# A change to a kernel

A Trainium2 kernel in Tile. Each change is traced through the code before it is run; then its result is given, and at the end why.

## The inputs

From the reference program:

~~~python
D_MODEL = 2048
BATCH = 1
SEQ = 256
DEPTH = 1
CTX_LEN = 256
GRID_W = 64
MIX_W = 2 * D_MODEL
SSD_W = MIX_W // 2
SSD_HEADS = 32
SSD_HEAD_DIM = SSD_W // SSD_HEADS
SSD_GROUPS = 8
SSD_STATE = 128
SSD_CHUNK = 128
CONV_W = 5
MLP_W = MIX_W - SSD_W
MLP_GROUPS = 16
MLP_GROUP_DIM = MLP_W // MLP_GROUPS
MLP_CHUNK = 128
GN = SSD_GROUPS * SSD_STATE
XBC_W = SSD_W + 2 * GN
DT_W = 2 * SSD_HEADS
IN_W = XBC_W + DT_W + SSD_W + 3 * MLP_W
EPS = 1e-6
kernel_name = "hybrid_ssd_chunkmlp_prefix_dit"
_drawn_inputs = setup_inputs
def setup_inputs(seed: int = 0) -> dict:
    key = jax.random.key(seed)
    ks = jax.random.split(key, 20)
    D = D_MODEL
    nrm = jax.random.normal
    x = nrm(ks[0], (BATCH, SEQ, D), jnp.float32)
    c = nrm(ks[1], (BATCH, D), jnp.float32)
    ctx = nrm(ks[2], (BATCH, CTX_LEN, D), jnp.float32)
    c_ctx = nrm(ks[3], (D,), jnp.float32)
    w_ada = nrm(ks[4], (DEPTH, D, 3 * D), jnp.float32) * (0.5 * D ** -0.5)
    b_ada = 0.01 * nrm(ks[5], (DEPTH, 3 * D), jnp.float32)
    g_pre = 1.0 + 0.05 * nrm(ks[6], (DEPTH, D), jnp.float32)
    g_post = 1.0 + 0.05 * nrm(ks[7], (DEPTH, D), jnp.float32)
    w_in = nrm(ks[8], (DEPTH, D, IN_W), jnp.float32) * D ** -0.5
    conv_w = nrm(ks[9], (DEPTH, CONV_W, XBC_W), jnp.float32) * CONV_W ** -0.5
    conv_b = 0.01 * nrm(ks[10], (DEPTH, XBC_W), jnp.float32)
    u_dt = jax.random.uniform(ks[11], (DEPTH, 2, SSD_HEADS), jnp.float32)
    dt0 = jnp.exp(u_dt * (np.log(0.1) - np.log(0.001)) + np.log(0.001))
    dt_bias = dt0 + jnp.log(-jnp.expm1(-dt0))
    a_log = jnp.log(jax.random.uniform(ks[12], (DEPTH, 2, SSD_HEADS), jnp.float32, 1.0, 16.0))
    d_skip = 1.0 + 0.1 * nrm(ks[13], (DEPTH, SSD_HEADS), jnp.float32)
    g_ssd = 1.0 + 0.05 * nrm(ks[14], (DEPTH, SSD_W), jnp.float32)
    g_v = 1.0 + 0.05 * nrm(ks[15], (DEPTH, MLP_W), jnp.float32)
    w_s = nrm(ks[16], (DEPTH, MLP_GROUPS, MLP_CHUNK, MLP_CHUNK), jnp.float32) * (0.5 * MLP_CHUNK ** -0.5)
    b_s = 1.0 + 0.05 * nrm(ks[17], (DEPTH, MLP_GROUPS, MLP_CHUNK), jnp.float32)
    g_mlp = 1.0 + 0.05 * nrm(ks[18], (DEPTH, MLP_W), jnp.float32)
    w_out = nrm(ks[19], (DEPTH, MIX_W, D), jnp.float32) * MIX_W ** -0.5
    return {"x": x, "c": c, "ctx": ctx, "c_ctx": c_ctx, "w_ada": w_ada, "b_ada": b_ada,
            "g_pre": g_pre, "g_post": g_post, "w_in": w_in, "conv_w": conv_w, "conv_b": conv_b,
            "dt_bias": dt_bias, "a_log": a_log, "d_skip": d_skip, "g_ssd": g_ssd, "g_v": g_v,
            "w_s": w_s, "b_s": b_s, "g_mlp": g_mlp, "w_out": w_out}
def setup_inputs(seed=0):
    import zlib
    import numpy as np
    out = dict(_drawn_inputs(seed))
    spreads = {}
    factors = {'ctx': 5.583,
     'c_ctx': 5.269,
     'b_ada': 4.933,
     'g_post': 3.74,
     'conv_b': 8.0,
     'd_skip': 5.914,
     'g_ssd': 5.385,
     'g_v': 8.0,
     'b_s': 6.198,
     'g_mlp': 5.461}
    for name, (base, spread) in spreads.items():
        noise = np.random.default_rng([zlib.crc32(name.encode()), seed]).standard_normal(out[name].shape)
        drawn = base * np.exp(spread * noise) if base else spread * noise
        out[name] = __import__('jax').numpy.asarray(drawn.astype(out[name].dtype))
    for name, factor in factors.items():
        out[name] = (out[name] * factor).astype(out[name].dtype)
    return out
~~~

## The kernel

This version passes the check below. Parts that the changes do not touch are left out, as marked.

~~~python
from contextlib import ExitStack
import concourse.bass as bass
import concourse.tile as tile
from concourse import mybir
from concourse.masks import make_identity
from concourse._compat import with_exitstack
F32 = mybir.dt.float32
F32R = mybir.dt.float32r
BF16 = mybir.dt.bfloat16
AF = mybir.ActivationFunctionType
ALU = mybir.AluOpType
PSUM = bass.MemoryType.PSUM
P = 128
D = 2048
KT = D // P
TOK = 512
EPS = 1e-6
NGRP = 8
FIRST = (0, 1, 2, 3, 12, 13, 15)
REST = tuple(i for i in range(32) if i not in FIRST)
NST = len(FIRST)
WST = 64 + NST * P
WH = 64 + 3 * P
NSING = 4
KD = 12
XROW = ((3, 4, 5), (6, 7, 8), (9, 10), (11, 12), (13,), (14, 15))
LAST = (-1, 4, 5, 0, 1, 2, 3, 6)
WSSD = (0, 1, 2, 3, 4, 12, 5, 6, 13, 7, 8, 14, 9, 10, 15, 11)
C_BADA, C_GPRE, C_GSSD, C_GMLP, C_BS, C_CW, C_CB, NPC = 0, 48, 64, 80, 96, 112, 272, 304
def _tile_order():
    order = []
    for g in range(NGRP):
        order += [2 * g, 2 * g + 1, 16 + g, 24 + g]
    return order
@with_exitstack
def tile_hybrid_ssd_mlp(
    ctx: ExitStack,
    tc: tile.TileContext,
    xch: bass.AP,
    xtok: bass.AP,
    ccols: bass.AP,
    crow: bass.AP,
    wada: bass.AP,
    pcols: bass.AP,
# ... lines 45 to 54 left out
):
    nc = tc.nc
    ORDER = _tile_order()
    def mkpool(**kw):
        return tc.tile_pool(reuse_waits="tile", **kw)
    cpool = ctx.enter_context(mkpool(name="cpool", bufs=1))
    hpool = ctx.enter_context(mkpool(name="hpool", bufs=1))
    wp = {}
    def load_raw(src, name):
        raw = wp["raw"].tile([P, 2048], F32, tag="raw", name=name)
        nc.sync.dma_start(raw, src)
        return raw
    def split(raw, n, name):
        hi = wp["spl"].tile([P, n], F32R, tag="hi", name=f"hi_{name}")
        lo = wp["spl"].tile([P, n], F32R, tag="lo", name=f"lo_{name}")
        nc.scalar.copy(hi, raw)
        nc.vector.tensor_tensor(lo, raw, hi.bitcast(F32), op=ALU.subtract)
        return hi, lo
    ypad = ctx.enter_context(mkpool(name="ypad", bufs=1, side="right"))
    ypad.tile([P, 120], F32, name="ypad")
    ypool = ctx.enter_context(mkpool(name="ypool", bufs=1, side="right"))
    y = ypool.tile([P, 2, D], F32, tag="big16", name="y")
    st = ExitStack()
    stx = st.enter_context(mkpool(name="stx", bufs=1, side="right"))
    wp["spl"] = st.enter_context(mkpool(name="spl0", bufs=3, side="right"))
    st2 = st.enter_context(mkpool(name="st2", bufs=2, side="right"))
    st3 = st.enter_context(mkpool(name="st3", bufs=3, side="right"))
    stp = st.enter_context(mkpool(name="stp", bufs=1, side="right"))
    wp["raw"] = st.enter_context(mkpool(name="raw0", bufs=6, side="right"))
    pc = cpool.tile([P, NPC], F32, name="pc")
    nc.scalar.dma_start(pc, pcols)
    dtc = stp.tile([P, 64], F32, name="dtc")
    ident = cpool.tile([P, P], F32, name="ident")
    make_identity(nc, ident)
    ones = cpool.tile([P, P], F32, name="ones")
    nc.vector.memset(ones, 1.0)
    def tri(pool, name, sgn, strict):
        t = pool.tile([P, P], F32, name=name)
        nc.gpsimd.memset(t, 1.0)
        nc.gpsimd.affine_select(
            out=t, in_=t, pattern=[[sgn, P]], compare_op=ALU.is_gt if strict else ALU.is_ge,
            fill=0.0, base=0, channel_multiplier=-sgn,
        )
        return t
    tri_le = tri(cpool, "tri_le", 1, False)
    tri_ge = tri(cpool, "tri_ge", -1, False)
    tri_lt = tri(cpool, "tri_lt", 1, True)
    tri_gt = tri(cpool, "tri_gt", -1, True)
    dsk = cpool.tile([P, 32], F32, name="dsk")
    hab = stp.tile([P, KT, 2, 2], F32, name="hab")
    bab = stp.tile([P, KT, 2], F32, name="bab")
    nc.vector.tensor_scalar(bab[:, :, 0], pc[:, C_BADA + 16 : C_BADA + 32], 1.0, None, op0=ALU.add)
    nc.vector.tensor_copy(bab[:, :, 1], pc[:, C_BADA : C_BADA + 16])
    gate = cpool.tile([P, 48], F32, name="gate")
    nc.gpsimd.memset(gate, 0.0)
    cpool.tile([P, 64], F32, name="cpad")
    hhi = [hpool.tile([P, TOK], F32R, name=f"hhi{k}") for k in range(KT)]
    hlo = [hpool.tile([P, TOK], F32R, name=f"hlo{k}") for k in range(KT)]
    def mm3(ps, whi, wlo, k, start, stop, lat_only=False):
        s = slice(256, 512) if lat_only else slice(0, 512)
        nc.tensor.matmul(ps, lhsT=whi, rhs=hhi[k][:, s], start=start, stop=False)
        nc.tensor.matmul(ps, lhsT=whi, rhs=hlo[k][:, s], start=False, stop=False)
        nc.tensor.matmul(ps, lhsT=wlo, rhs=hhi[k][:, s], start=False, stop=stop)
    def bc(ap, axis, n):
        u = ap.unsqueeze(axis)
        shp = list(u.shape)
        shp[axis] = n
        return u.to_broadcast(shp)
    def yseg(j):
        return y[:, j // 4, (j % 4) * 512 : (j % 4 + 1) * 512]
    zq = (yseg(2), yseg(3), yseg(7)[:, 0:256])
    zdt = yseg(1)
    slot = (1, 2, 0, 3)
    zt, e = yseg(5)[:, 0:256], yseg(5)[:, 256:512]
    s1, pl = yseg(6)[:, 0:256], yseg(6)[:, 256:512]
    s2 = yseg(4)[:, 0:256]
    at = y[:, 0, 256:512].rearrange("p (t h) -> p t h", t=4)
    fold = yseg(7)[:, 256:320]
    A = yseg(7)[:, 320:384]
    nc.vector.tensor_reduce(fold, ident.rearrange("p (g m) -> p m g", g=2), axis=mybir.AxisListType.X, op=ALU.add)
    acp = ctx.enter_context(mkpool(name="acp", bufs=2, space=PSUM))
    sps = ctx.enter_context(mkpool(name="sps", bufs=6, space=PSUM))
    def spt(shape, name):
        return sps.tile(shape, F32, tag="s", name=name)
    xT = stx.tile([P, KT, TOK], F32, name="xT")
    epsc = stp.tile([P, 1], F32, name="epsc")
    nc.vector.memset(epsc, EPS)
    sc = stp.tile([P, KT, 32], F32, name="sc")
    nc.vector.memset(sc, 0.0)
    sc2 = stp.tile([P, KT, 2], F32, name="sc2")
    nc.sync.dma_start(sc2, ccols)
    crw = wp["raw"].tile([P, 2048], F32, tag="raw", name="crw")[0:1, 0:1024].rearrange("o (v k) -> o v k", v=2)
    nc.sync.dma_start(crw, crow[:, KD * P :].unsqueeze(0))
    cb, cbj = (yseg(2), yseg(3)), yseg(0)
    part = {}
    sel = stp.tile([P, 4, 32], F32, name="sel")
    nc.vector.tensor_reduce(sel[:, 0], ident.rearrange("p (g m) -> p m g", g=4), axis=mybir.AxisListType.X, op=ALU.add)
    nc.vector.tensor_copy(sel[:, 1:4], bc(sel[:, 0], 1, 3))
    ada_raw = {}
    UNITS = [(kt,) for kt in range(NSING)] + [(m, m + 1) for m in range(NSING, KT, 2)]
    def ada_place(ci):
        if ci < 2 * NSING:
            return ci // 2, 64, 8 * (ci % 2), 8
        return (ci - 2 * NSING) // 4 + NSING, 128, 4 * (ci % 4 - 1), 4
    def ada_load(*cs):
        for ci in cs:
            ada_raw[ci] = load_raw(wada[ci], f"ada_{ci}")
    ada_ps = {}
    def ada_rows(c):
        u, k0 = c // 2, 8 * (c % 2)
        if k0 == 0:
            ada_ps[u] = spt([P, 512], f"psada{u}")
        ps = ada_ps[u]
        raw = ada_raw.pop(c)
        for kk in range(8):
            g = kk % 4
            nc.tensor.matmul(ps[32 * g : 32 * g + 32, 0:256], lhsT=sc[:, k0 + kk, :], rhs=raw[:, kk * 256 : (kk + 1) * 256],
                             start=k0 == 0 and kk < 4, stop=k0 > 0 and kk >= 4)
    def ada_keep(u):
        cp = st2.tile([P, 256], F32, tag="cp", name=f"adac{u}")
        nc.vector.tensor_copy(cp, ada_ps[u][:, 0:256])
        ada_ps[u] = cp, ada_ps[u][:, 256:260]
    def ada_sum(u):
        cp, pt = ada_ps[u]
        for q in range(2):
            nc.tensor.matmul(pt[:, 2 * q : 2 * q + 2], lhsT=cp[:, q * P : (q + 1) * P], rhs=sel[:, 0, 0:2],
                             start=True, stop=True)
    def ada_one(u):
        pt = ada_ps.pop(u)[1]
        for q in range(2):
            nc.scalar.activation(hab[:, u, q, :], pt[:, 2 * q : 2 * q + 2], AF.Identity, bias=bab[:, u, q : q + 1])
    def ada_mm(ci):
        u, n, k0, nk = ada_place(ci)
        if k0 == 0:
            ada_ps[u] = spt([P, 512], f"psada{u}")
        ps = ada_ps[u]
        raw = ada_raw.pop(ci)
        for kk in range(nk):
            k = k0 + kk
            for g in range(4):
                o = (kk * 4 + g) * n
                nc.tensor.matmul(ps[32 * g : 32 * g + 32, 0:n], lhsT=sc[:, k, :], rhs=raw[:, o : o + n],
                                 start=k == 0, stop=k == (KT if u < NSING else KD) - 1)
    def ada_part(u, i):
        q, v = divmod(i, 2)
        if i == 0:
            part[u] = ada_raw.pop(4 * u - 2 * NSING), st2.tile([P, 4, 2], F32, tag="part", name=f"part{u}")
        raw, acc = part[u]
        nc.vector.scalar_tensor_tensor(cbj, raw[:, q * 512 : (q + 1) * 512], 1.0, cb[v], op0=ALU.mult, op1=ALU.mult,
                                       accum_out=acc[:, q, v : v + 1])
    def ada_bias(u):
        acc = part[u][1]
        m = UNITS[u][0]
        nc.vector.tensor_tensor(acc, acc, bc(bab[:, m : m + 2].rearrange("p k q -> p (k q)"), 2, 2), op=ALU.add)
    def ada_fin(u):
        ps = ada_ps.pop(u)
        n = 64 * len(UNITS[u])
        tr = st2.tile([P, 128], F32, tag="row", name=f"adat{u}")
        nc.vector.transpose(tr[:, 0:n], ps[:, 0:n])
        m = UNITS[u][0]
        b = part.pop(u)[1] if u in part else bc(bab[:, m], 2, 2)
        nc.vector.tensor_tensor(hab[:, m : m + n // 64].rearrange("p k q v -> p (k q) v"),
                                tr[:, 0:n].rearrange("p (q r) -> p q r", r=32)[:, :, 0:2], b, op=ALU.add)
    ET = mybir.EngineType
# ... lines 219 to 221 left out
    def wst_load(kt):
        w = st3.tile([P, WST], F32, tag="wst", name=f"wst{kt}")
        nc.sync.dma_start(w, wst[kt])
        wraw[kt] = w
    for t in range(4):
        nc.sync.dma_start(xT[:, 4 * t : 4 * t + 4, :].rearrange("p k t -> p (k t)"), xch[t])
    ada_load(0)
    def ada_load2(c):
        ada_raw[c] = raw = wp["raw"].tile([P, 2048], F32, tag="raw", name=f"ada_{c}")
        for hf in range(2):
            nc.sync.dma_start(raw[:, hf * 1024 : (hf + 1) * 1024], wada[c][:, hf * 1024 : (hf + 1) * 1024])
    ada_load2(1)
    wraw[0] = st3.tile([P, WST], F32, tag="wst", name="wst0")
    for a, b in ((0, WH), (WH, WST)):
        nc.sync.dma_start(wraw[0][:, a:b], wst[0][:, a:b])
    ada_load(2)
    ada_load2(3)
    wst_load(1)
    ada_load(4, 5)
    nc.scalar.activation(sc[:, :, 0:2], sc2, AF.Silu)
    nc.scalar.activation(crw, crw, AF.Silu)
    nc.scalar.activation(sc2[:, 0, 0:1], epsc, AF.Sqrt)
    psw = spt([P, 512], "psw")
    def warm(*ns):
        for n in ns:
            nc.tensor.matmul(psw[:, 0:n], lhsT=ones, rhs=ones[:, 0:1].to_broadcast([P, n]), start=True, stop=True)
    warm(512, 512, 512)
    for v in range(2):
        pcv = acp.tile([P, 512], F32, tag="acc", name=f"pscb{v}")
        nc.tensor.matmul(pcv, lhsT=ones[0:1, :], rhs=crw[:, v], start=True, stop=True)
        nc.scalar.copy(cb[v], pcv)
    pss = spt([P, TOK], "pss")
    for k in range(KT):
        sq = yseg((1, 6, 0, 4, 5)[k % 5])
        if k % 2:
            nc.vector.tensor_tensor(sq, xT[:, k, :], xT[:, k, :], op=ALU.mult)
        else:
            nc.scalar.activation(sq, xT[:, k, :], AF.Square)
        g = k % 4
        nc.tensor.matmul(pss[32 * g : 32 * g + 32, :], lhsT=ones[:, 0:32], rhs=sq, start=k < 4, stop=k >= KT - 4)
        if g == 3:
            warm(512)
            if k < 12:
                warm(256)
    rb, ss4 = yseg(4), yseg(5)
    nc.vector.transpose(ss4, pss)
    psb = spt([P, KT], "psb")
    nc.tensor.matmul(psb, lhsT=sel.rearrange("p g m -> p (g m)"), rhs=ss4.rearrange("p (b i) -> p b i", i=32)[:, :, 0],
                     start=True, stop=True)
    rc = stp.tile([P, KT], F32, name="rc")
    nc.scalar.activation(rc, psb, AF.Sqrt, bias=epsc, scale=1.0 / D)
    nc.vector.reciprocal(rc, rc)
    nc.vector.tensor_copy(ss4.rearrange("p (b i) -> p b i", i=32), bc(rc, 2, 32))
    nc.vector.transpose(rb, ss4)
    ada_mm(0)
    ada_mm(1)
    warm(512, 512)
    psdt = spt([P, TOK], "psdt")
    psx = []
    for i in range(6):
        psx.append(spt([P, 512], f"psx{i}") if i < 4 else acp.tile([P, 512], F32, tag="acc", name=f"psx{i}"))
    psx.append(psx[3][:, 256:512])
    psx[3] = psx[3][:, 0:256]
    sp0 = {}
    def split_hi(kt, a=0, b=WST):
        if a == 0:
            sp0[kt] = (wp["spl"].tile([P, WST + 64], F32R, tag="hi", name=f"hi_st{kt}"),
                       wp["spl"].tile([P, WST - 64], F32R, tag="lo", name=f"lo_st{kt}"))
        nc.scalar.copy(sp0[kt][0][:, 64 + a : 64 + b], wraw[kt][:, a:b])
    def split_dt(kt):
        hi = sp0[kt][0]
        nc.vector.tensor_tensor(hi[:, 0:64], wraw[kt][:, 0:64], hi[:, 64:P].bitcast(F32), op=ALU.subtract)
    def split_lo(kt, a=64, b=WST):
        hi, lo = sp0[kt]
        nc.vector.tensor_tensor(lo[:, a - 64 : b - 64], wraw[kt][:, a:b], hi[:, 64 + a : 64 + b].bitcast(F32), op=ALU.subtract)
    def scale_x(kt):
        nc.vector.scalar_tensor_tensor(xT[:, kt, :], xT[:, kt, :], pc[:, C_GPRE + kt : C_GPRE + kt + 1], rb,
                                       op0=ALU.mult, op1=ALU.mult)
    def make_h(kt):
        sl = (slice(256, 512), slice(0, 256))
        for t in (hhi[kt], xT[:, kt, :]):
            for v, s in enumerate(sl):
                nc.scalar.activation(t[:, s], xT[:, kt, s], AF.Identity, bias=hab[:, kt, 1, v : v + 1],
                                     scale=hab[:, kt, 0, v : v + 1])
    def make_hl(kt):
        nc.vector.tensor_tensor(hlo[kt], xT[:, kt, :], hhi[kt].bitcast(F32), op=ALU.subtract)
    def dt_tok():
        nc.scalar.copy(zdt, psdt)
        ps = spt([P, 4, 64], "pstok")
        for t in range(4):
            nc.tensor.matmul(ps[:, slot[t], :], lhsT=zdt[:, t * P : (t + 1) * P], rhs=fold, start=True, stop=True)
        nc.vector.tensor_tensor(zt.rearrange("p (t h) -> p t h", t=4), ps, bc(dtc, 1, 4), op=ALU.add)
    def row_steps(kt):
        m = [("m", i) for i in range(-1, NST)]
        if kt == KT - 1:
            out_ = [("m", i) for i in LAST]
            out_.insert(3, ("t", 0))
            for i in range(2):
                out_.insert(out_.index(("m", 4 + i)) + 1, ("z", i))
            return out_
        n = kt + 1
        c_, d_, l_, h_, e_ = [(w, n) for w in ("c", "d", "l", "h", "e")]
        m0 = [("m", -1), ("p", 0), ("p", 1), ("p", 2), ("w", 0), ("q", 0), ("q", 1), ("q", 2)]
        m1 = [("m", i) for i in range(3, NST)]
        u = (n - NSING) // 2 + NSING
        x = [("x", k) for k in XROW[kt]] if kt < len(XROW) else []
        p = 4 * u - 2 * NSING
        if n < NSING:
            r = [("r", 2 * n), ("r", 2 * n + 1)]
            q = 8 if n == 1 else 6
            v = [("v", (NSING, i)) for i in range(4)] if n == NSING - 1 else []
            return (m0[:q] + r + [c_, ("k", n), d_, ("l1", n)] + m1[:1] + [("g", n), ("o", n), h_, ("l2", n)] + x[:1]
                    + [e_] + x[1:] + v + m0[q:] + m1[1:])
        if kt % 2 == 0:
            v = [("v", (u + 1, i)) for i in range(4)] if n + 1 < KT else []
            return [e_, c_, d_, l_] + v + x + m0 + m1
        v = [("v", (u, i)) for i in range(4, 8)] + [("b", u)]
        a = [("a", c) for c in range(p + 1, p + 4)]
        t = v + [("f", u), h_, d_, l_, e_] + x + [("h", n + 1)]
        if n == NSING:
            return m0[:5] + a[:2] + m0[5:] + m1[:1] + a[2:] + [c_] + t + m1[1:]
        return a[:1] + m0 + a[1:] + [c_] + t + m1
    STEPS = {"a": ada_mm, "f": ada_fin, "v": lambda ui: ada_part(*ui), "b": ada_bias, "r": ada_rows, "x": scale_x, "e": make_hl, "k": ada_keep, "g": ada_sum, "o": ada_one,
             "h": make_h, "c": split_hi, "d": split_dt, "l": split_lo,
             "l1": lambda n: split_lo(n, 64, WH), "l2": lambda n: split_lo(n, WH)}
    def dt_mm(kt, low):
        nc.tensor.matmul(psdt, lhsT=sp0[kt][0][:, 0:P], rhs=(hhi, hlo)[low][kt], start=kt == 0 and not low,
                         stop=kt == KT - 1 and bool(low))
    def step(kt, what, i):
        if what in STEPS:
            STEPS[what](i)
# ... lines 353 to 385 left out
    for kt in range(KT):
        cs = (2 * kt + 6, 2 * kt + 7) if kt + 3 < KT else ()
        if kt < NSING - 2:
            wst_load(kt + 2)
        ada_load(*cs)
        if NSING - 2 <= kt < KT - 2:
            wst_load(kt + 2)
        if kt == 5:
            nc.sync.dma_start(dtc, dtp[0:1].partition_broadcast(P))
            nc.sync.dma_start(A, dtp[1:2].partition_broadcast(P))
            nc.sync.dma_start(dsk, dskip.partition_broadcast(P))
        for what, i in row_steps(kt):
            step(kt, what, i)
    st.close()
    wp["raw"] = ctx.enter_context(mkpool(name="rawp", bufs=4))
    wp["spl"] = ctx.enter_context(mkpool(name="splp", bufs=4))
    cvs = ExitStack()
    drp = ctx.enter_context(mkpool(name="drp", bufs=1, space=bass.MemoryType.DRAM))
# ... lines 404 to 412 left out
    def load_to(n):
        while pos[0] < min(n, len(stream)):
            raws[pos[0]] = load_raw(stream[pos[0]], f"w{pos[0]}")
            pos[0] += 1
    def raw_half(u):
        load_to(u // 2 + 3)
        return raws[u // 2][:, (u % 2) * 1024 : (u % 2 + 1) * 1024]
    def split_hi(u):
        raw = raw_half(u)
        hi = wp["spl"].tile([P, 1024], F32R, tag="hi", name=f"hi_w{u}")
        nc.scalar.copy(hi, raw)
        halves[u] = (hi, None)
    def split_lo(u):
        hi = halves[u][0]
        lo = wp["spl"].tile([P, 1024], F32R, tag="lo", name=f"lo_w{u}")
        nc.vector.tensor_tensor(lo, raw_half(u), hi.bitcast(F32), op=ALU.subtract)
        halves[u] = (hi, lo)
    def split_to(n):
        while pos[1] < min(n, 2 * len(stream)):
            u = pos[1]
            raw = raw_half(u)
            if u in hold:
                for q in range(2):
                    rq, t = raw[:, q * 512 : (q + 1) * 512], hold[u] + q
                    nc.scalar.copy(hhi[t], rq)
                    nc.vector.tensor_tensor(hlo[t], rq, hhi[t].bitcast(F32), op=ALU.subtract)
            else:
                halves[u] = split(raw, 1024, f"w{u}")
            pos[1] += 1
    def half(u):
        if pos[1]:
            split_to(u + 4)
        else:
            later(0.1, lambda: split_hi(u + 3))
            later(1.4, lambda: split_lo(u + 3))
        return halves.pop(u)
    queue = []
    now = [0.0]
    seq = [0]
    def later(dt, fn):
        queue.append((now[0] + dt, seq[0], fn))
        seq[0] += 1
    def pump(dt=0.0, flush=False):
        now[0] += dt
        while True:
            due = [q for q in queue if flush or q[0] <= now[0]]
            if not due:
                return
            q = min(due)
            queue.remove(q)
            q[2]()
    done = {}
    def conv_tile(i, src, d0, ds):
# ... lines 466 to 470 left out
        T = {}
        def tap0():
            if ch < 16:
                o = cv3.tile([P, n], F32, tag="xs", name=f"xbc{i}")
            else:
                o = cv2.tile([P, n], F32, tag="cs" if lat else "bs", name=f"xbc{i}")
            nc.scalar.activation(o, src, AF.Identity, bias=pc[:, C_CB + i : C_CB + i + 1], scale=cw[:, 2:3])
            T["o"] = o
# ... lines 479 to 492 left out
        def silu():
            nc.scalar.activation(T["o"], T["o"], AF.Silu)
            done[i] = T["o"]
        later(d0, tap0)
        later(d0 + 0.9, taps)
        later(d0 + ds, silu)
    dtt = cv1.tile([P, 4, 64], F32, name="dtt")
    ed = cv1.tile([P, 384], F32, name="ed")
    acol = yseg(7)[:, 384:512].rearrange("p (a h) -> p a h", a=4)
    arow = yseg(6)[0:32].rearrange("p (a q) -> p a q", a=4)
    acs = drp.tile([32, 4 * P], F32, name="acs")
    eu = ed.rearrange("p (u h) -> p u h", h=32)
    def wctx(t, d):
        return eu[:, 4 + t if d == 0 else t]
    def wlt(d):
        return eu[:, 3 - d]
    eac = ed[:, 192:320].rearrange("p (c d h) -> p c d h", c=2, d=2)
    eat = ed[:, 320:384].rearrange("p (d h) -> p d h", d=2)
    def dt_all():
# ... lines 512 to 527 left out
        nc.vector.scalar_tensor_tensor(dtt.rearrange("p t h -> p (t h)"), zt, 0.0, pl, op0=ALU.max, op1=ALU.add)
        nc.vector.scalar_tensor_tensor(at, dtt, -1.0, bc(A, 1, 4), op0=ALU.mult, op1=ALU.mult)
        split_lo(2)
    def dt_decay():
# ... lines 532 to 534 left out
        terms = [
            (tri_lt, slice(0, 3), slice(3, 8, 2)),
            (tri_gt, slice(3, 6), slice(0, 5, 2)),
            (ones, slice(1, 5, 3), slice(3, 5)),
            (tri_le, slice(6, 9, 2), slice(0, 7, 6)),
            (tri_ge, slice(7, 10, 2), slice(1, 8, 6)),
            (ones, slice(10, 12), slice(0, 8, 7)),
        ]
        for n, (m, dst, src) in enumerate(terms):
            nc.tensor.matmul(pu[:, dst, :], lhsT=m, rhs=a8[:, src, :], start=n == 0, stop=n == len(terms) - 1)
        nc.scalar.activation(ed, psd, AF.Exp)
    def dt_weights():
        d8 = dtt.rearrange("p t (d h) -> p (t d) h", d=2)
        nc.vector.tensor_tensor(eu[:, 0:3], eu[:, 0:3], d8[:, 3:8:2], op=ALU.mult)
        nc.vector.tensor_tensor(eu[:, 3:6], eu[:, 3:6], d8[:, 0:5:2], op=ALU.mult)
    def dt_rows():
        psa = spt([32, 4, P], "psa")
        for d in range(2):
            for c in range(2):
                nc.tensor.matmul(psa[:, d * 2 + c, :], lhsT=at[:, 3 * c, d * 32 : (d + 1) * 32],
                                 rhs=tri_le if d == 0 else tri_ge, start=True, stop=True)
        nc.scalar.copy(arow, psa)
    def dt_out():
        nc.gpsimd.dma_start(acs, arow.rearrange("h a q -> h (a q)"))
        row_load(0)
    def dt_cols():
        pst = spt([P, 4, 32], "pst")
        for a in range(4):
            nc.tensor.transpose(pst[:, a, :], arow[:, a, :], ident[0:32, 0:32])
        nc.scalar.mul(acol, pst, -1.0)
    rows_ = {}
    def row_load(g):
        if g >= NGRP:
            return
        R = cv1.tile([P, 4, 2, 2, P], F32, tag="R", name=f"R{g}")
        nc.gpsimd.dma_start(R.rearrange("p h d c q -> p (h d c q)"),
                            acs[4 * g : 4 * g + 4, :].rearrange("h x -> (h x)").unsqueeze(0).partition_broadcast(P))
        rows_[g] = R
    gs_ = {}
    def hp(ap):
        return ap.rearrange("p (h q) -> p h q", h=4)
    def ssd_x(g, xi):
        S = gs_.setdefault(g, {})
        if xi == 0:
            S["xk"] = cv2.tile([P, 4, 256], F32, tag="xk", name=f"xk{g}")
        xk = S["xk"]
        xt = done.pop(4 * g + xi)
        p = spt([P, 4, P], f"ptx{g}{xi}")
        for t in range(4):
            nc.tensor.transpose(p[:, t, :], xt[:, t * P : (t + 1) * P], ident)
        S["ptx", xi] = p
    def ssd_xc(g, xi):
        nc.scalar.copy(gs_[g]["xk"][:, :, xi * P : (xi + 1) * P], gs_[g]["ptx", xi])
    def ssd_w(g):
        S = gs_[g]
        xk, h4 = S["xk"], slice(4 * g, 4 * g + 4)
        xw = cv1.tile([P, 2, 2, 256], F32, tag="xw", name=f"xw{g}")
        for t in range(2):
            for d in range(2):
                nc.gpsimd.tensor_tensor(hp(xw[:, t, d, :]), hp(xk[:, t, :]), bc(wctx(t, d)[:, h4], 2, 64), op=ALU.mult)
        xl = cv1.tile([P, 2, 256], F32, tag="xl", name=f"xl{g}")
        for d in range(2):
            nc.gpsimd.tensor_tensor(hp(xl[:, d, :]), hp(xk[:, 2 + d, :]), bc(wlt(d)[:, h4], 2, 64), op=ALU.mult)
        S["xw"], S["xl"] = xw, xl
    def ssd_b(g):
        bt = done[4 * g + 2]
        bk = cv1.tile([P, 4, P], F32, tag="bk", name=f"bk{g}")
        p = spt([P, 4, P], f"ptb{g}")
        for t in range(4):
            nc.tensor.transpose(p[:, t, :], bt[:, t * P : (t + 1) * P], ident)
        S = gs_.setdefault(g, {})
        S["bk"], S["ptb"] = bk, p
    def ssd_bc(g):
        nc.scalar.copy(gs_[g]["bk"], gs_[g]["ptb"])
    def ssd_d(g, c, h2):
        R = rows_[g]
        for h in (h2, h2 + 1):
            for d in range(2):
                nc.scalar.activation(R[:, h, d, c, :], R[:, h, d, c, :], AF.Identity,
                                     bias=acol[:, 2 * d + c, 4 * g + h : 4 * g + h + 1])
    def ssd_min(g, c):
        R = rows_[g]
        if c == 0:
            gs_.setdefault(g, {})["E"] = cv1.tile([P, 2, 4, P], F32, tag="E", name=f"E{g}")
        nc.vector.tensor_tensor(gs_[g]["E"][:, c], R[:, :, 0, c, :], R[:, :, 1, c, :], op=ALU.min)
        if c == 1:
            row_load(g + 1)
    def ssd_e(g):
        E = gs_[g]["E"]
        nc.scalar.activation(E, E, AF.Exp)
    def plan_d(d0, g, step):
        if g < NGRP:
            for n in range(4):
                later(d0 + n * step, lambda n=n: ssd_d(g, n // 2, 2 * (n % 2)))
    def plan_e(d0, g):
        if g < NGRP:
            later(d0, lambda: ssd_min(g, 0))
            later(d0 + 0.7, lambda: ssd_min(g, 1))
            later(d0 + 2, lambda: ssd_e(g))
    def ssd_cb(g):
        S = gs_[g]
        bt, ct = done[4 * g + 2], done[4 * g + 3]
        pcb = spt([P, 2, P], f"pcb{g}")
        for c in range(2):
            nc.tensor.matmul(pcb[:, c, :], lhsT=bt[:, 256 + c * P : 384 + c * P], rhs=ct[:, c * P : (c + 1) * P],
                             start=True, stop=True)
        S["pcb"] = pcb
    def ssd_cbm(g):
        S = gs_[g]
        cbf = cv1.tile([P, 2, P], F32, tag="cbf", name=f"cbf{g}")
        cbb = cv1.tile([P, 2, P], F32, tag="cbb", name=f"cbb{g}")
        nc.vector.tensor_tensor(cbb, S["pcb"], bc(tri_ge, 1, 2), op=ALU.mult)
        nc.vector.tensor_tensor(cbf, S["pcb"], bc(tri_le, 1, 2), op=ALU.mult)
        S["cbf"], S["cbb"] = cbf, cbb
    def ssd_states(g):
        S = gs_[g]
        bk, xw, xl = S["bk"], S["xw"], S["xl"]
        psc = spt([P, 2, 256], f"psc{g}")
        for t in range(2):
            nc.tensor.matmul(psc, lhsT=bk[:, t, :], rhs=xw[:, t], start=t == 0, stop=t == 1)
        psl = spt([P, 2, 256], f"psl{g}")
        for d in range(2):
            nc.tensor.matmul(psl[:, d, :], lhsT=bk[:, 2 + d, :], rhs=xl[:, d, :], start=True, stop=True)
        S["psc"], S["psl"] = psc, psl
    def ssd_hc(g):
        S = gs_[g]
        S["hs"] = cv1.tile([P, 2, 2, 256], F32, tag="hs", name=f"hs{g}")
        nc.scalar.copy(S["hs"].rearrange("p c d x -> p (c d) x")[:, 0:4:3, :], S["psc"])
    def ssd_hd(g):
        hs, h4 = gs_[g]["hs"], slice(4 * g, 4 * g + 4)
        for d in range(2):
            c = 1 - d
            nc.gpsimd.tensor_tensor(hp(hs[:, c, d, :]), hp(hs[:, 1 - c, d, :]), bc(eat[:, d, h4], 2, 64), op=ALU.mult)
    def ssd_hl(g):
        S = gs_[g]
        for d in range(2):
            hd = S["hs"][:, 1 - d, d, :]
            nc.vector.tensor_tensor(hd, S["psl"][:, d, :], hd, op=ALU.add)
    def ssd_mb(g, c):
        S = gs_[g]
        M = cv1.tile([P, 4, P], F32, tag="M", name=f"M{g}{c}")
        nc.gpsimd.tensor_tensor(M, bc(S["cbb"][:, c, :], 1, 4),
                                bc(dtt[:, 3 * c, 32 + 4 * g : 36 + 4 * g], 2, P), op=ALU.mult)
        S["M"] = M
    def ssd_m(g, c):
        S = gs_[g]
        E, M = S["E"], S["M"]
        for h in range(4):
            nc.vector.scalar_tensor_tensor(M[:, h, :], S["cbf"][:, c, :], dtt[:, 3 * c, 4 * g + h : 4 * g + h + 1],
                                           M[:, h, :], op0=ALU.mult, op1=ALU.add)
        nc.vector.tensor_tensor(E[:, c], M, E[:, c], op=ALU.mult)
    def yg(g, c):
        return y[:, c, g * 256 : (g + 1) * 256]
    def ssd_sk(g):
        for c in range(2):
            nc.gpsimd.tensor_tensor(hp(yg(g, c)), hp(gs_[g]["xk"][:, 2 + c, :]), bc(dsk[:, 4 * g : 4 * g + 4], 2, 64),
                                    op=ALU.mult)
    def ssd_o(g):
        S = gs_[g]
        ct, hs = done[4 * g + 3], S["hs"]
        S["pso"] = [spt([P, 2, 256], f"pso{g}{c}") for c in range(2)]
        for c in range(2):
            nc.tensor.matmul(S["pso"][c], lhsT=ct[:, c * P : (c + 1) * P], rhs=hs[:, c], start=True, stop=True)
    def ssd_yo(g, c):
        S = gs_[g]
        h4 = slice(4 * g, 4 * g + 4)
        yo = cv1.tile([P, 2, 256], F32, tag=f"yo{c}", name=f"yo{g}{c}")
        nc.vector.tensor_tensor(yo.rearrange("p d (h q) -> p d h q", h=4),
                                S["pso"][c].rearrange("p d (h q) -> p d h q", h=4),
                                bc(eac[:, c, :, h4], 3, 64), op=ALU.mult)
        S["yo", c] = yo
    def ssd_ya(g, c):
        yo = gs_[g]["yo", c]
        for d in range(2):
            nc.gpsimd.tensor_tensor(yg(g, c), yg(g, c), yo[:, d, :], op=ALU.add)
    def ssd_yd(g):
        S = gs_[g]
        E, xk = S["E"], S["xk"]
        ps = spt([P, 2, 2, P], f"psy{g}")
        for c in range(2):
            for q in range(2):
                for hh in range(2):
                    h = 2 * q + hh
                    nc.tensor.matmul(ps[64 * hh : 64 * hh + 64, c, q, :], lhsT=xk[:, 2 + c, h * 64 : (h + 1) * 64],
                                     rhs=E[:, c, h, :], start=True, stop=True)
        S["psy"] = ps
    def ssd_yc(g):
        S = gs_[g]
        S["yc"] = cv1.tile([P, 2, 2, P], F32, tag="M", name=f"yc{g}")
        nc.scalar.copy(S["yc"], S["psy"])
    def ssd_yt(g):
        S = gs_[g]
        S["pty"] = spt([P, 2, 2, P], f"pty{g}")
        for c in range(2):
            for q in range(2):
                nc.tensor.transpose(S["pty"][:, c, q, :], S["yc"][:, c, q, :], ident)
    def ssd_yf(g):
        ya = y[:, :, g * 256 : (g + 1) * 256]
        nc.vector.tensor_tensor(ya, ya, gs_[g]["pty"].rearrange("p c q k -> p c (q k)"), op=ALU.add)
# ... lines 734 to 761 left out
    later(9.2, dt_cols)
    later(2.5, lambda: nc.scalar.copy(zq[2], psx[6]))
    plan_tile(0, psx[0], 5, ds=7.5, tx=9.5)
    plan_tile(1, psx[1], 12.5, ds=8.5, tx=12.3)
# ... lines 766 to 771 left out
    for n, i in enumerate(REST):
        lat = ORDER[i] >= 24
        ps = acp.tile([P, 256 if lat else 512], F32, tag="acc", name=f"psx{i}")
# ... lines 775 to 788 left out
    ssq = cpool.tile([P, 3, 2, 4], F32, name="ssq")
    rr = cpool.tile([P, 3, 2], F32, name="rr")
    def rms(i):
        nc.vector.tensor_reduce(rr[:, i, :], ssq[:, i], axis=mybir.AxisListType.X, op=ALU.add)
        nc.vector.tensor_scalar(rr[:, i, :], rr[:, i, :], 1.0 / D, EPS, op0=ALU.mult, op1=ALU.add)
        nc.scalar.activation(rr[:, i, :], rr[:, i, :], AF.Sqrt)
        nc.vector.reciprocal(rr[:, i, :], rr[:, i, :])
    lt = ExitStack()
    gs = ExitStack()
    L_ = {}
    def open_lat():
        cvs.close()
        L_["big"] = ctx.enter_context(mkpool(name="big", bufs=2, side="right"))
        L_["lt2"] = lt.enter_context(mkpool(name="lt2", bufs=2))
        gsp = gs.enter_context(mkpool(name="gsp", bufs=1))
        L_["vt"] = L_["big"].tile([P, 2, D], F32, tag="b16", name="vt")
        L_["cb2"] = gsp.tile([P, D], F32, name="cb2")
        L_["junk2"] = gsp.tile([P, D], BF16, name="junk2")
        nc.gpsimd.dma_start(L_["cb2"], crow[0:1].partition_broadcast(P))
        nc.scalar.activation(L_["cb2"], L_["cb2"], AF.Silu)
    def gate_tile(j):
        raw = load_raw(wada[2 * KT + j], f"gate{j}")
        nc.vector.scalar_tensor_tensor(L_["junk2"], raw, 1.0, L_["cb2"], op0=ALU.mult, op1=ALU.mult,
                                       accum_out=gate[:, j : j + 1])
    def gate_bcast():
        gs.close()
        gp = ctx.enter_context(mkpool(name="gp", bufs=1, side="right"))
        G = gp.tile([P, D], F32, name="G")
        L_["G"] = G
        nc.gpsimd.dma_start(G, gpost.partition_broadcast(P))
        nc.vector.tensor_tensor(gate[:, 0:16], gate[:, 0:16], pc[:, C_BADA + 32 : C_BADA + 48], op=ALU.add)
        nc.vector.tensor_copy(gate[:, 32:48], gate[:, 0:16])
        gh = gp.tile([48, P], F32R, name="gh")
        gl = gp.tile([48, P], F32R, name="gl")
        g1 = gp.tile([48, P], F32R, name="g1")
        gd = gp.tile([48, 4, P], F32R, name="gd")
        gk = gp.tile([48, KT], F32, name="gk")
        nc.scalar.copy(g1, ones[0:48])
        nc.vector.tensor_tensor(gk, ident[0:48, 0:16], ident[0:48, 32:48], op=ALU.add)
        def rows():
            ps = spt([48, P], "psgt")
            nc.tensor.matmul(ps, lhsT=gate, rhs=ident, start=True, stop=True)
            nc.scalar.copy(gh, ps)
            nc.vector.tensor_tensor(gl, ps, gh.bitcast(F32), op=ALU.subtract)
            nc.vector.tensor_copy(gh[32:48], gl[32:48].bitcast(F32))
        def expand(j):
            nc.vector.tensor_tensor(gd, bc(gh.bitcast(F32), 1, 4), bc(gk[:, 4 * j : 4 * j + 4], 2, P), op=ALU.mult)
        def spread(j):
            p = spt([P, 512], f"pg{j}")
            nc.tensor.matmul(p, lhsT=g1, rhs=gd, start=True, stop=True)
            gb = G[:, j * 512 : (j + 1) * 512]
            nc.vector.tensor_tensor(gb, p, gb, op=ALU.mult)
            if j < 3:
                expand(j + 1)
# ... lines 843 to 846 left out
    def trans_split(src, j4, pair, gcol, dst_hi, dst_lo, nm):
        p = spt([P, 2, 256], f"pt{nm}{j4}{pair}")
        for jj in range(2):
            j = j4 * 4 + pair * 2 + jj
            for tk in range(2):
                nc.tensor.transpose(p[:, jj, tk * P : (tk + 1) * P], src[:, tk, j * P : (j + 1) * P], ident)
        for jj in range(2):
            j = j4 * 4 + pair * 2 + jj
            gc = pc[:, gcol + j : gcol + j + 1]
            nc.scalar.mul(dst_hi(j), p[:, jj, :], gc)
            nc.vector.scalar_tensor_tensor(dst_lo(j), p[:, jj, :], gc, dst_hi(j).bitcast(F32),
                                           op0=ALU.mult, op1=ALU.subtract)
    def lat_v(j4, pa):
        cols = slice(j4 * 512, (j4 + 1) * 512)
        for tk in range(2):
            nc.scalar.copy(L_["vt"][:, tk, cols], pa[tk])
            sqj = L_["lt2"].tile([P, 512], BF16, tag="sqj", name=f"sqv{j4}{tk}")
            nc.scalar.activation(sqj, pa[tk], AF.Square, accum_out=ssq[:, 0, tk, j4 : j4 + 1])
        if j4 == 3:
            rms(0)
    def lat_vn(j4):
        cols = slice(j4 * 512, (j4 + 1) * 512)
        gvb = L_["lt2"].tile([P, 512], F32, tag="gvb", name=f"gvb{j4}")
        nc.gpsimd.dma_start(gvb, gv[:, cols].partition_broadcast(P))
        ws = L_["lt2"].tile([P, 4, P], F32, tag="ws", name=f"ws{j4}")
        nc.gpsimd.dma_start(ws, wsp[:, 4 * j4 : 4 * j4 + 4, :])
        for tk in range(2):
            vb = L_["vt"][:, tk, cols]
            nc.vector.scalar_tensor_tensor(vb, vb, rr[:, 0, tk : tk + 1], gvb, op0=ALU.mult, op1=ALU.mult)
        L_["ws"] = ws
    def lat_sg(j4):
        ws = L_["ws"]
        L_["sg"] = []
        for tk in range(2):
            p = spt([P, 512], f"psg{j4}{tk}")
            for gi in range(4):
                g = 4 * j4 + gi
                nc.tensor.matmul(p[:, gi * P : (gi + 1) * P], lhsT=ws[:, gi, :],
                                 rhs=L_["vt"][:, tk, g * P : (g + 1) * P], start=True, stop=True)
            L_["sg"].append(p)
    def lat_u(j4, pa):
        for tk in range(2):
            ub = L_["lt2"].tile([P, 512], F32, tag="uz", name=f"ub{j4}{tk}")
            nc.scalar.copy(ub, pa[tk])
            p = L_["sg"][tk]
            for gi in range(4):
                g = 4 * j4 + gi
                s = slice(gi * P, (gi + 1) * P)
                nc.vector.scalar_tensor_tensor(L_["vt"][:, tk, g * P : (g + 1) * P], p[:, s],
                                               pc[:, C_BS + g : C_BS + g + 1], ub[:, s], op0=ALU.add, op1=ALU.mult)
    def lat_z(kind, j4, pa):
        src = L_["vt"] if kind == 2 else y
        cols = slice(j4 * 512, (j4 + 1) * 512)
        if kind == 3 and j4 == 0:
            L_["yah"] = L_["big"].tile([P, KT, 256], F32R, tag="b16", name="yah")
            L_["yal"] = L_["big"].tile([P, KT, 256], F32R, tag="b16", name="yal")
        for tk in range(2):
            sz = L_["lt2"].tile([P, 512], F32, tag="uz", name=f"sz{kind}{j4}{tk}")
            nc.scalar.activation(sz, pa[tk], AF.Silu)
            tb = src[:, tk, cols]
            nc.vector.tensor_tensor(tb, tb, sz, op=ALU.mult)
            sqj = L_["lt2"].tile([P, 512], BF16, tag="sqj", name=f"sq{kind}{j4}{tk}")
# ... lines 909 to 911 left out
    def lat_t(kind, j4, pair):
        if kind == 2:
            trans_split(L_["vt"], j4, pair, C_GMLP, lambda j: hhi[j][:, 0:256], lambda j: hlo[j][:, 0:256], "m")
        else:
            yah, yal = L_["yah"], L_["yal"]
            trans_split(y, j4, pair, C_GSSD, lambda j: yah[:, j, :], lambda j: yal[:, j, :], "a")
    base = 2 * len(REST)
    for blk in range(16):
        kind, j4 = divmod(blk, 4)
        if blk == 0:
            pa = [acp.tile([P, 512], F32, tag="acc", name="pa00"), spt([P, 512], "pa01")]
        elif blk % 2 == 0:
            pa = [acp.tile([P, 512], F32, tag="acc", name=f"pa{blk}{tk}") for tk in range(2)]
# ... lines 925 to 929 left out
        for u in range(8):
# ... lines 931 to 940 left out
            if blk == 0 and u == 7:
                pump(flush=True)
                man.close()
                pos[1] = max(halves) + 1
# ... lines 945 to 957 left out
    base += 128
    pump(flush=True)
    lt.close()
    op1 = ctx.enter_context(mkpool(name="op1", bufs=1))
    op2 = ctx.enter_context(mkpool(name="op2", bufs=2))
    G, yah, yal = L_["G"], L_["yah"], L_["yal"]
    ob = ypool.tile([P, 2, D], F32, tag="big16", name="ob")
    oss = op1.tile([P, 2, 5], F32, name="oss")
    ro = op1.tile([P, 2], F32, name="ro")
    def oproj(hf, banks, order):
        live = {}
# ... lines 969 to 981 left out
    def ofinish(tk, b, c0=0, n=512, own=None):
        t = slice(tk * P, (tk + 1) * P)
        p = bk1[tk * 4 + b][:, c0 : c0 + n] if own is None else own
        for j in range(12, 16):
            wh, wl = (h[4 * (j - 12) + b][:, c0 : c0 + n] for h in (hhi, hlo))
            nc.tensor.matmul(p, lhsT=yah[:, j, t], rhs=wh, start=own is not None and j == 12, stop=False)
            nc.tensor.matmul(p, lhsT=yah[:, j, t], rhs=wl, start=False, stop=False)
            nc.tensor.matmul(p, lhsT=yal[:, j, t], rhs=wh, start=False, stop=j == 15)
    plain = [(j, tk, b) for j in range(16) for b2 in (0, 2) for tk in range(2) for b in (b2, b2 + 1)]
    bk0 = [acp.tile([P, 512], F32, tag="acc", name=f"pm{i}") if i < 2 else spt([P, 512], f"pm{i}") for i in range(8)]
# ... lines 992 to 995 left out
    bk1 = [acp.tile([P, 512], F32, tag="acc", name=f"pq{i}") if i < 2 else spt([P, 512], f"pq{i}") for i in range(8)]
# ... lines 997 to 1000 left out
    epso = op1.tile([P, 2], F32, name="epso")
# ... lines 1002 to 1004 left out
    def o_add(p, tk, c0, n):
        o = ob[:, tk, c0 : c0 + n]
        nc.vector.scalar_tensor_tensor(o, p, rr[:, 2, tk : tk + 1], o, op0=ALU.mult, op1=ALU.add)
    def o_sq(tk, i, c0, n):
        sqj = op2.tile([P, 512], BF16, tag="sqo", name=f"sqo{tk}{i}")
        nc.scalar.activation(sqj[:, 0:n], ob[:, tk, c0 : c0 + n], AF.Square, accum_out=oss[:, tk, i : i + 1])
    def o_gate(tk, c0, n):
        b, q = divmod(c0, 512)
        if q == 0:
            ogs[tk, b] = op2.tile([P, 512], F32, tag="og", bufs=5, name=f"og{tk}{b}")
        nc.vector.tensor_tensor(ogs[tk, b][:, q : q + n], ob[:, tk, c0 : c0 + n], L_["G"][:, c0 : c0 + n], op=ALU.mult)
    def o_sum(tk, b):
        o_add(bk1[tk * 4 + b], tk, 512 * b, 512)
        o_sq(tk, b, 512 * b, 512)
        o_gate(tk, 512 * b, 512)
    def o_rec(tk):
        nc.vector.reciprocal(ro[:, tk : tk + 1], ro[:, tk : tk + 1])
    def o_out(tk, b, q):
        cs = slice(b * 512, (b + 1) * 512)
        xb = xf[tk][:, cs]
        nc.vector.scalar_tensor_tensor(xb, ogs[tk, b], ro[:, tk : tk + 1], xb, op0=ALU.mult, op1=ALU.add)
        q.dma_start(out[tk * P : (tk + 1) * P, cs], xb)
# ... lines 1027 to 1030 left out
    pr = acp.tile([P, 512], F32, tag="acc", name="pr")[:, 0:256]
# ... lines 1032 to 1038 left out
    for b in range(3):
        o_out(0, b, nc.scalar if b % 2 else nc.sync)
        if b == 0:
            o_sum(1, 0)
# ... lines 1043 to 1045 left out
    px = spt([P, 512], "px")
    nc.tensor.matmul(px, lhsT=ident, rhs=xf[1][:, 1024:1536], start=True, stop=False)
    o_add(bk1[7], 1, 1536, 512)
    o_sq(1, 3, 1536, 256)
# ... lines 1050 to 1058 left out
    dg = op1.tile([P, P], F32, name="dg")
    nc.scalar.mul(dg, ident, ro[:, 1:2])
    nc.tensor.matmul(px, lhsT=dg, rhs=ogs[1, 2], start=False, stop=True)
    for b in (0, 1, 3):
        o_out(1, b, nc.sync)
    xb = xf[1][:, 1024:1536]
    nc.scalar.copy(xb, px)
    nc.scalar.dma_start(out[P : 2 * P, 1024:1536], xb)
    man.close()
_INS = ["xch", "xtok", "ccols", "crow", "wada", "pcols", "dtp", "dskip", "gpost", "gv", "wst", "wxbc", "wlat", "wsp", "wout"]
_OUTS = [((256, 2048), "float32")]
def _layout(i):
    import numpy as np
    i = {k: np.asarray(v) for k, v in i.items()}
    x, c, cx = i["x"][0], i["c"][0], i["ctx"][0]
    w_in, w_out, w_ada = i["w_in"][0], i["w_out"][0], i["w_ada"][0]
    order = _tile_order()
    a = {}
    xc = np.concatenate([cx, x], axis=0)
    a["xch"] = xc.T.reshape(4, 4, P, TOK).transpose(0, 2, 1, 3).reshape(4, P, D)
    a["xtok"] = x.reshape(2, P, D)
    a["ccols"] = np.stack([c.reshape(KT, P).T, i["c_ctx"].reshape(KT, P).T], axis=2)
    wada = np.empty((48, P, D), w_ada.dtype)
    ss = w_ada[:, : 2 * D].reshape(KT, P, 2, KT, 4, 32)[:, :, ::-1].transpose(0, 1, 4, 3, 2, 5)
    sd = w_ada[KD * P :, : 2 * D].reshape((KT - KD) * P, 2, KT, P)[:, ::-1].transpose(0, 2, 1, 3)
    for kt in range(NSING):
        r = ss[:, :, :, kt] if kt == 0 else ss[:, :, :, kt].transpose(0, 1, 3, 2, 4)
        wada[2 * kt : 2 * kt + 2] = r.reshape(2, 8, P, 256).transpose(0, 2, 1, 3).reshape(2, P, D)
    for m in range(NSING, KT, 2):
        wada[2 * m] = sd[:, m : m + 2].transpose(3, 1, 2, 0).reshape(P, D)
        wada[2 * m + 1 : 2 * m + 4] = ss[:KD, :, :, m : m + 2].reshape(3, 4, P, 512).transpose(0, 2, 1, 3).reshape(3, P, D)
    wada[32:] = w_ada[:, 2 * D :].reshape(KT, P, 16, P).transpose(2, 3, 0, 1).reshape(16, P, D)
    a["wada"] = wada
    cw = i["conv_w"][0].reshape(5, 32, P)[:, order].transpose(2, 1, 0).reshape(P, 160)
    cb = i["conv_b"][0].reshape(32, P)[order].T
    a["pcols"] = np.concatenate(
        [i["b_ada"][0].reshape(48, P).T, i["g_pre"][0].reshape(KT, P).T, i["g_ssd"][0].reshape(KT, P).T,
         i["g_mlp"][0].reshape(KT, P).T, i["b_s"][0].T, cw, cb], axis=1)
    a["dtp"] = np.stack([i["dt_bias"][0].reshape(64), i["a_log"][0].reshape(64)])
    a["dskip"] = i["d_skip"].reshape(1, 32)
    a["gpost"] = i["g_post"].reshape(1, D)
    a["gv"] = i["g_v"].reshape(1, D)
    a["crow"] = np.stack([c.reshape(D), i["c_ctx"].reshape(D)])
    wk = w_in.reshape(KT, P, -1)
    xbc = wk[:, :, :4096].reshape(KT, P, 32, P)[:, :, order]
    a["wst"] = np.concatenate([wk[:, :, 4096:4160], xbc[:, :, list(FIRST)].reshape(KT, P, NST * P)], axis=2)
    a["wxbc"] = xbc[:, :, list(REST)].transpose(2, 1, 0, 3).reshape(len(REST), P, D)
    cols = {"z": 4160, "u": 6208, "v": 8256, "m": 10304}
    blocks = []
    for n in "vumz":
        w = wk[:, :, cols[n] : cols[n] + 2048].reshape(4, 4, P, 4, 512)
        blocks.append(w.transpose(3, 0, 2, 1, 4).reshape(16, P, 2048))
    a["wlat"] = np.concatenate(blocks, axis=0)
    a["wsp"] = i["w_s"][0].transpose(2, 0, 1)
    a["wout"] = w_out.reshape(32, P, D)
    return a
def kernel(**inputs):
    import numpy as _np
    import concourse.bacc as _bacc
    import concourse.tile as _tile
    from concourse import mybir as _mybir
# ... lines 1120 to 1123 left out
    for name in _INS:
        a = _np.ascontiguousarray(laid[name])
        arrays[f"in_{name}_dram"] = a
        args.append(nc.dram_tensor(f"in_{name}_dram", a.shape, _mybir.dt.from_np(a.dtype), kind="ExternalInput").ap())
    for n, (shape, dtype) in enumerate(_OUTS):
        dt = _mybir.dt.from_np(_np.dtype(dtype))
        args.append(nc.dram_tensor(f"out_{n}_dram", shape, dt, kind="ExternalOutput").ap())
    with _tile.TileContext(nc) as tc:
        tile_hybrid_ssd_mlp(tc, *args)
    r = _run(nc, [arrays], core_ids=[0])
    return r.results[0]["out_0_dram"].reshape(1, 256, 2048)
~~~

## The check

Each version is built for the chip and then run in the instruction-level simulator with its race detector on. The run must end, and the outputs must be finite and agree with the reference within bounds. A version can fail by a data race, a semaphore race, a deadlock, NaN or inf, wrong values, a read of memory that it has not written, or a refusal by the build. The simulator fills memory that was never written with NaN and refuses most reads of bytes that still belong to an earlier tile. Tile gives a tile its slot at its first write; tiles of one tag take their slots in the order in which the code first writes them, while other ready work may be reordered; a deadlock over slots is found when the kernel is built.

## Change 1, to the kernel above

~~~diff
--- before.py
+++ after.py
@@ -23,7 +23,7 @@
 WH = 64 + 3 * P
 NSING = 4
 KD = 12
-XROW = ((3, 4, 5), (6, 7, 8), (9, 10), (11, 12), (13,), (14, 15))
+XROW = ((3, 4, 5), (6, 7, 8), (9,), (10, 11), (12, 13), (14, 15))
 LAST = (-1, 4, 5, 0, 1, 2, 3, 6)
 WSSD = (0, 1, 2, 3, 4, 12, 5, 6, 13, 7, 8, 14, 9, 10, 15, 11)
 C_BADA, C_GPRE, C_GSSD, C_GMLP, C_BS, C_CW, C_CB, NPC = 0, 48, 64, 80, 96, 112, 272, 304
@@ -143,8 +143,7 @@
     nc.vector.memset(sc, 0.0)
     sc2 = stp.tile([P, KT, 2], F32, name="sc2")
     nc.sync.dma_start(sc2, ccols)
-    crw = wp["raw"].tile([P, 2048], F32, tag="raw", name="crw")[0:1, 0:1024].rearrange("o (v k) -> o v k", v=2)
-    nc.sync.dma_start(crw, crow[:, KD * P :].unsqueeze(0))
+    sqr = wp["raw"].tile([P, 2048], F32, tag="raw", name="sqr")
     cb, cbj = (yseg(2), yseg(3)), yseg(0)
     part = {}
     sel = stp.tile([P, 4, 32], F32, name="sel")
@@ -239,24 +238,29 @@
     wst_load(1)
     ada_load(4, 5)
     nc.scalar.activation(sc[:, :, 0:2], sc2, AF.Silu)
-    nc.scalar.activation(crw, crw, AF.Silu)
     nc.scalar.activation(sc2[:, 0, 0:1], epsc, AF.Sqrt)
     psw = spt([P, 512], "psw")
     def warm(*ns):
         for n in ns:
             nc.tensor.matmul(psw[:, 0:n], lhsT=ones, rhs=ones[:, 0:1].to_broadcast([P, n]), start=True, stop=True)
     warm(512, 512, 512)
+    pcv = [acp.tile([P, 512], F32, tag="acc", name=f"pscb{v}") for v in range(2)]
     for v in range(2):
-        pcv = acp.tile([P, 512], F32, tag="acc", name=f"pscb{v}")
-        nc.tensor.matmul(pcv, lhsT=ones[0:1, :], rhs=crw[:, v], start=True, stop=True)
-        nc.scalar.copy(cb[v], pcv)
+        dgc = yseg(4 + v)
+        nc.vector.tensor_tensor(dgc.rearrange("p (k q) -> p k q", k=KT - KD), bc(ident, 1, KT - KD),
+                                bc(sc[:, KD:, v], 2, P), op=ALU.mult)
+        nc.tensor.matmul(pcv[v], lhsT=ones, rhs=dgc, start=True, stop=True)
+    nc.scalar.copy(cb[0], pcv[0])
+    sqs = [sqr[:, q * 512 : (q + 1) * 512] for q in range(4)] + [yseg(1), yseg(6), yseg(0)]
     pss = spt([P, TOK], "pss")
     for k in range(KT):
-        sq = yseg((1, 6, 0, 4, 5)[k % 5])
+        sq = sqs[k % 7]
         if k % 2:
             nc.vector.tensor_tensor(sq, xT[:, k, :], xT[:, k, :], op=ALU.mult)
         else:
             nc.scalar.activation(sq, xT[:, k, :], AF.Square)
+            if k == 0:
+                nc.scalar.copy(cb[1], pcv[1])
         g = k % 4
         nc.tensor.matmul(pss[32 * g : 32 * g + 32, :], lhsT=ones[:, 0:32], rhs=sq, start=k < 4, stop=k >= KT - 4)
         if g == 3:
@@ -804,7 +808,7 @@
         L_["vt"] = L_["big"].tile([P, 2, D], F32, tag="b16", name="vt")
         L_["cb2"] = gsp.tile([P, D], F32, name="cb2")
         L_["junk2"] = gsp.tile([P, D], BF16, name="junk2")
-        nc.gpsimd.dma_start(L_["cb2"], crow[0:1].partition_broadcast(P))
+        nc.gpsimd.dma_start(L_["cb2"], crow.partition_broadcast(P))
         nc.scalar.activation(L_["cb2"], L_["cb2"], AF.Silu)
     def gate_tile(j):
         raw = load_raw(wada[2 * KT + j], f"gate{j}")
@@ -1098,7 +1102,7 @@
     a["dskip"] = i["d_skip"].reshape(1, 32)
     a["gpost"] = i["g_post"].reshape(1, D)
     a["gv"] = i["g_v"].reshape(1, D)
-    a["crow"] = np.stack([c.reshape(D), i["c_ctx"].reshape(D)])
+    a["crow"] = c.reshape(1, D)
     wk = w_in.reshape(KT, P, -1)
     xbc = wk[:, :, :4096].reshape(KT, P, 32, P)[:, :, order]
     a["wst"] = np.concatenate([wk[:, :, 4096:4160], xbc[:, :, list(FIRST)].reshape(KT, P, NST * P)], axis=2)
~~~

### Trace

1. The hunks, in order.
- `XROW`: `scale_x(10)` moves from row 2 to row 3 and `scale_x(12)` from row 3 to row 4. This touches `xT` slices and their order against `make_h`.
- `crw` and its DMA are removed. A new tile `sqr` [128, 2048] F32 is declared under tag "raw" (pool `raw0`, bufs=6), with no write at that point.
- The `Silu` on `crw` is removed.
- `cb[v]` is now built from `dgc = yseg(4 + v)`, `ident` and `sc[:, KD:, v]` by a K=128 matmul into `pcv[v]` (tag "acc", bufs=2). The copy of `cb[1]` moves into trip k=0 of the squares loop.
- The square buffers become four quarters of `sqr` plus `yseg(1)`, `yseg(6)`, `yseg(0)`, indexed `k % 7`.
- The `cb2` DMA reads `crow` whole.
- `crow` becomes shape (1, 2048).

2. Does every `scale_x(k)` still run once and before `make_h(k)`? The new tuple covers 3 to 15, each once. `x` sits in rows 0 to 5.
- `make_h(10)` comes from `("h", n + 1)` with n=9, which is an even row whose list has no `h_`. Odd rows from 3 to 13 carry both `h_` (n = kt+1) and `("h", n + 1)`.
- So row 3 makes h 4 and 5, row 5 makes 6 and 7, row 7 makes 8 and 9, row 9 makes 10 and 11, and so on.
- x 4 and 5 are in row 0, x 6 to 8 in row 1, x 9 in row 2, x 10 and 11 in row 3, x 12 and 13 in row 4, x 14 and 15 in row 5.
- `h_` for n=3 is in row 2, and x 3 is in row 0.

Every scale of `XROW` precedes its use by at least two rows, so the reordering is harmless.

3. Do the values of `cb[v]` hold? The old value was `silu(crow[v, 1536 + j])` on every partition, j in 0..511.
- `dgc[p, k, q] = ident[p, q] * sc[p, 12 + k, v]`. `bc(ident, 1, 4)` is [128, 4, 128], and `bc(sc[:, KD:, v], 2, P)` is [128, 4, 128].
- The matmul with `lhsT=ones` sums over p, giving `sc[q, 12 + k, v]` at column k·128+q.
- `ccols` holds `c.reshape(KT, P).T`, so this is `silu(c[(12 + k)·128 + q])`, the same as before. v=1 is `c_ctx` in both versions.
- `sc[:, :, 0:2]` is written by the `Silu` line just above.
- The output is 512 fp32, one bank, with `start=True`. Both SBUF inputs of the vector op start at partition 0.

The result equals the old one.

4. Do the `yseg` aliases collide? `yseg(4)` and `yseg(5)` are written as `dgc`, read by the matmuls, and later rewritten as `rb` and `ss4`. All are views of the one tile `y`, so Tile tracks them. `cb` is `yseg(2)` and `yseg(3)`, which are not among `sqs`. `cb[1]` is copied at k=0, and its first read is `ada_part` in row 2. `pcv[0]` and `pcv[1]` take both "acc" slots and are released by the two scalar copies. `psx4` and `psx5` get those slots later. Each `sq` is written in full before its matmul: k=0..3 use the `sqr` quarters, k=4..6 the `yseg` views, k=7 quarter 0 again, k=15 quarter 1.

5. `crow.partition_broadcast(P)` on a (1, 2048) tensor names the same bytes as the old `crow[0:1]`. The removed DMA was the other printed reader of `crow`, and it leaves no wait behind that anything needs.

6. Where does `sqr` fall in the order of tag "raw"? A tile gets its slot at its first write, and tiles of one tag are first written in code order.
- Before the change: `crw` (its DMA follows the declaration at once), `ada_0` from `ada_load(0)`, `ada_1` from `ada_load2(1)`, `ada_2`, `ada_3` from `ada_load2(3)`, then `ada_load(4, 5)`. That makes seven tiles over six slots. `crw` is first and is released after the two `pcv` matmuls, which need no ada tile. `ada_5` then takes its slot. This accounts for the count of seven against `bufs=6` in the passing code.
- After the change, the first write of `sqr` is `nc.scalar.activation(sq, xT[:, k, :], AF.Square)` at k=0, which comes after `ada_load(4, 5)`. The order is `ada_0` to `ada_5`, filling all six slots, and `sqr` is seventh.

`sqr` must therefore wait for the release of one of `ada_0` to `ada_5`.

7. What releases an ada tile? `ada_0` and `ada_1` are read by `ada_mm(0)` and `ada_mm(1)`, which the code writes after the squares loop. Their needs are these:
- `ada_place(0)` gives u=0, n=64, k0=0, nk=8.
- The operands are `sc` and `raw`, neither of which depends on `sqr`, `pss` or `rb`.
- The output is `ada_ps[0] = spt([P, 512], "psada0")`, a new tile of tag "s".

On data alone the scheduler could lift these matmuls ahead of the `pss` matmuls, since ready work may be reordered. The tag "s" order rules that out here.

8. The order of first writes under tag "s" is `psw` (`warm(512, 512, 512)`), then `pss` (the k=0 matmul, `rhs=sq`), then `psb`, then `psada0` (first matmul of `ada_mm(0)`). Six slots are ample, but `psada0` cannot be first written before `pss` and `psb`. The first write of `pss` reads `sqs[0]`, which is `sqr[:, 0:512]`. `psb` reads `ss4`, the transpose of the complete `pss`. The chain closes on itself:
- `sqr` needs a "raw" slot.
- That needs the release of an ada tile, so `ada_mm(0)` must finish.
- That needs the first write of `psada0`, which comes after those of `pss` and `psb`.
- Those need the square written into `sqr`.

9. Can another ada tile free a slot? `ada_1` accumulates into the same `psada0`. `ada_2` to `ada_5` are read by `ada_rows(2n)` and `ada_rows(2n + 1)` for n = 1 and 2, into `psada1` and `psada2`. Those are allocated by `spt` in rows 0 and 1, later still in the tag "s" order. No tile among the six can be released before `sqr` is written. The omitted lines 219 to 221 precede the loads, and `step` is partly left out but is called only after the squares loop, so the cycle rests on printed lines alone.

10. Space is unchanged: `sqr` has the same shape and tag as `crw`, and `pcv` uses the same pool and size.

11. Weighing: steps 2 to 5 and 10 close, with values, aliases and operands sound. Steps 6 to 9 show a slot cycle between tag "raw" and tag "s" that holds on every schedule allowed by first-write ordering within a tag. It would be found at build time, before any instruction runs, so no fault of the simulated run could come first. The remaining doubt is whether an omitted line alters slot order. The forecast is a deadlock over slots, with the first square waiting for a "raw" slot that only `ada_mm(0)` can free.

Verdict before the run: it deadlocks (chance of passing: 10 in 100).

### Result

The version deadlocked.

~~~text
DeadlockException: Deadlock detected!
Tile sqr_163 (needed by I-206, InstActivation from kernel.py::261) is waiting for a slot of tag 'raw' of pool 'raw0' (bufs=6); all of that tag's slots are held by ada_0_173, ada_1_175, ada_2_181, ada_3_183, ada_4_188, ada_5_190.
Tile wst3_412 (needed by I-413, InstDMACopy from kernel.py::223) is waiting for a slot of tag 'wst' of pool 'st3' (bufs=3); all of that tag's slots are held by wst0_178, wst1_186, wst2_346.
If the tiles on a line above must be live at the same time, raise bufs= for their tag or give some of them another tag.
  line 1135, in kernel: with _tile.TileContext(nc) as tc:
~~~

## Trying a fix

Steps 6 to 9 found it: sqr_163, waiting at I-206 while ada_0 to ada_5 hold all six raw0 slots, is the cycle traced there. The wst3_412 line is likely a knock-on. The repair puts the first write of sqr before that of ada_5.

~~~diff
--- before.py
+++ after.py
@@ -237,5 +237,5 @@
     ada_load2(3)
     wst_load(1)
-    ada_load(4, 5)
+    ada_load(4)
     nc.scalar.activation(sc[:, :, 0:2], sc2, AF.Silu)
     nc.scalar.activation(sc2[:, 0, 0:1], epsc, AF.Sqrt)
@@ -268,4 +268,5 @@
             if k < 12:
                 warm(256)
+    ada_load(5)
     rb, ss4 = yseg(4), yseg(5)
     nc.vector.transpose(ss4, pss)
~~~

The first writes of tag raw become ada_0 to ada_4, sqr, ada_5: six slots reach the first square, and ada_5 takes the slot of sqr once the squares and their matmuls end, which need no ada tile. The load still precedes ada_rows(5) in row 1. No space is added. The risk is a queue order on nc.sync, or a fault in the left-out lines that the deadlock hid; both look small. Chance of passing: 88 in 100.

The patched version passed the check.

The patched version passed, so the slot cycle is gone in the simulator; it was not run on a chip. The patch cures the fault and keeps the whole change. It gives up the overlap of the `ada_5` load with the squares: that load now waits until the k=15 matmul has read `sqr`. The patch left tag `wst` alone, so the `wst3` wait was no deadlock of its own, though the printed lines do not show how it was reached. The run tested no hunk alone.

## Why change 1 failed

The rule that decides is Tile's: tiles of one tag are first written in code order, and each gets its slot at that write, so a `tile()` call placed early takes no slot.

Before the change, `crw` was filled by a DMA right after its declaration, and its release after the `pscb` matmuls needed no ada tile. Moving the first write into the squares loop lost that protection. The "s" half of the cycle follows from the code; the message does not print it.

On a chip. The build stops while the instructions are being ordered, so no program exists and nothing reaches a chip.

The trace in hindsight. Steps 6 and 8 decided the case and hold. The deadlock arose at build time, on the `TileContext` line, and the patched version passed with only the place of `ada_load(5)` changed. That settles the doubt in step 11 about left-out lines changing the slot order.

Step 2 is false in its first point: `make_h(10)` does not come from `("h", n + 1)` with n=9, since that is row 8, an even row that makes no h. It is the `h_` of row 9, with n=10. The conclusion of step 2 holds for the scales of `XROW`: the smallest gap is two rows, for x 3, scaled in row 0 and used in row 2.

Step 5 rested partly on left-out lines, which may hold other readers of `crow`. Step 9 named the left-out part of `step`, but its cycle does not need those lines.

To carry over. When a change moves the first write of a tile, re-list the tag's first writes in code order and count them against `bufs`. For each tile past the limit, check that some holder's release does not depend on it, including through the first-write order of another tag.
